# A change to a kernel

A Trainium2 kernel in Tile. Each change is traced through the code before it is run; then its result is given, and at the end why.

## The inputs

From the reference program:

~~~python
D_MODEL = 1024
BATCH = 1
SEQ = 512
DEPTH = 1
N_MEM = 256
A_HEADS = 4
A_HEAD_DIM = 64
A_V_DIM = 2 * A_HEAD_DIM
B_GROUPS = ((128, 1), (512, 4), (2048, 16))
B_HEADS_PER_GROUP = 4
B_HEAD_DIM = 128
C_HEADS = 4
C_HEAD_DIM = 128
N_BRANCHES = 3
BRANCH_WIDTH = 512
D_FF = -(-8 * D_MODEL // (3 * 256)) * 256
Q_BLOCK = 128
EPS = 1e-6
ALIBI_MAX_BIAS = 8.0
A_QK_COLS = A_HEADS * 2 * A_HEAD_DIM
A_V_COLS = A_HEADS * A_V_DIM
B_COLS = len(B_GROUPS) * B_HEADS_PER_GROUP * B_HEAD_DIM
C_Q_COLS = C_HEADS * C_HEAD_DIM
IN_SIZES = (A_QK_COLS, A_QK_COLS, A_V_COLS, B_COLS, B_COLS, B_COLS, C_Q_COLS)
D_IN = sum(IN_SIZES)
DEPTH_2 = 2
CHUNK = 64
D_MIX = D_MODEL
D_A = D_MIX // 2
D_B = D_MIX - D_A
HGRN_KDIM = 128
HGRN_HEADS = D_A // HGRN_KDIM
HGRN_VDIM = D_A // HGRN_HEADS
POOL_WINDOWS = (2, 4, 8, 16)
POOL_GROUPS = len(POOL_WINDOWS)
POOL_CH = D_B // POOL_GROUPS
D_IN_2 = 4 * D_A + D_B
D_FF_2 = ((8 * D_MODEL // 3) + 127) // 128 * 128
XA_HEADS = 4
def setup_inputs(seed=0):
    out = dict(first_inputs(seed))
    for name, value in second_inputs(seed + 1).items():
        if name != "x":
            out[name + "_2"] = value
    return out
def setup_inputs(seed=0):
    import zlib
    import numpy as np
    out = dict(_drawn_inputs(seed))
    spreads = {}
    factors = {'b_gate': 8.0,
     'a_q_norm': 4.396,
     'a_k_norm': 4.758,
     'a_lambda_k1': 8.0,
     'a_lambda_q2': 8.0,
     'a_subln': 4.902,
     'b_q_norm': 8.0,
     'b_k_norm': 8.0,
     'mem_norm': 8.0,
     'c_q_norm': 8.0,
     'c_k_norm': 8.0,
     'norm_ffn': 2.847,
     'xa_norm_2': 5.387,
     'mem_norm_2': 3.686,
     'ffn2_norm_2': 4.833}
    for name, (base, spread) in spreads.items():
        noise = np.random.default_rng([zlib.crc32(name.encode()), seed]).standard_normal(out[name].shape)
        drawn = base * np.exp(spread * noise) if base else spread * noise
        out[name] = __import__('jax').numpy.asarray(drawn.astype(out[name].dtype))
    for name, factor in factors.items():
        out[name] = (out[name] * factor).astype(out[name].dtype)
    return out
~~~

## The kernel

This version passes the check below. Parts that the changes do not touch are left out, as marked.

~~~python
from contextlib import ExitStack
import numpy as np
import concourse.bass as bass
import concourse.tile as tile
from concourse import mybir
F32 = mybir.dt.float32
F32R = mybir.dt.float32r
U32 = mybir.dt.uint32
I32 = mybir.dt.int32
U8 = mybir.dt.uint8
AF = mybir.ActivationFunctionType
ALU = mybir.AluOpType
AX = mybir.AxisListType
T, D, F, M = 512, 1024, 2816, 256
FT = F // 128
EPS = 1e-6
NEG = -1.0e30
FGROUPS = ((0, 8), (8, 8), (16, 6))
POOLW = (2, 4, 8, 16)
COLS = [
    ("norm_mix", 8), ("mem_norm", 8), ("norm_ffn", 8), ("b_gate", 24),
    ("a_q_norm", 1), ("a_k_norm", 1), ("a_subln", 1), ("b_q_norm", 1), ("b_k_norm", 1),
# ... lines 23 to 27 left out
COL = {}
NCOL = 0
# ... lines 30 to 32 left out
def wstat(w):
    k, m = w.shape
    return np.ascontiguousarray(
        w.reshape(k // 128, 128, m // 128, 128).transpose(2, 1, 0, 3)
    ).reshape(m // 128, 128, k)
def wmov(w):
    k, m = w.shape
    return np.ascontiguousarray(w.reshape(k // 128, 128, m).transpose(1, 0, 2)).reshape(128, -1)
def layout(i):
    a = {}
    perm = np.arange(T).reshape(128, 4).T.reshape(-1)
    x = i["x"][0]
    a["x"] = np.ascontiguousarray(x[perm].T).reshape(8, 128, T)
    a["mem"] = np.ascontiguousarray(i["mem"][0].T).reshape(8, 128, M)
    a["mem2"] = np.ascontiguousarray(i["mem_2"][0].T).reshape(8, 128, M)
    cols = np.zeros((128, NCOL), np.float32)
    for n, w in COLS:
        v = np.asarray(i[n], np.float32).reshape(-1)
        if v.size == 64:
            v = np.concatenate([v, v])
        cols[:, COL[n]:COL[n] + w] = v.reshape(w, 128).T
    a["cols"] = cols
    w = i["w_in"][0]
    aq, ak, av, bq, bk, bv, cq = np.split(w, np.cumsum([512, 512, 512, 1536, 1536, 1536]).tolist(), axis=1)
    units = []
    for h in range(4):
        s = slice(h * 128, h * 128 + 128)
        units.append(wmov(np.concatenate([aq[:, s], ak[:, s], av[:, s]], 1)))
    for j in range(4):
        for g in range(3):
            s = slice(g * 512 + j * 128, g * 512 + j * 128 + 128)
            units.append(wmov(np.concatenate([bq[:, s], bk[:, s], bv[:, s]], 1)))
    a["units"] = np.stack(units)
    a["wcq"] = wmov(cq)
    wm = i["w_mem_kv"][0]
    a["wck"], a["wcv"] = wmov(wm[:, :512]), wmov(wm[:, 512:])
    a["wgate"] = wstat(i["w_gate"][0])
    a["wbranch"] = np.stack([wstat(i["w_branch"][0, g]) for g in range(3)])
    a["wout"] = wstat(i["w_out"][0])
    a["w1"] = np.stack([wstat(i["w_ffn_gate"][0])] + [wstat(i[f"ffn{n}_w1_2"][l]) for l in range(2) for n in (1, 2)])
    a["w3"] = np.stack([wstat(i["w_ffn_up"][0])] + [wstat(i[f"ffn{n}_w3_2"][l]) for l in range(2) for n in (1, 2)])
    a["w2"] = np.stack([wstat(i["w_ffn_down"][0])] + [wstat(i[f"ffn{n}_w2_2"][l]) for l in range(2) for n in (1, 2)])
    wi = i["w_in_2"]
    a["wmix"] = np.stack([wstat(np.concatenate([wi[l][:, :1024], wi[l][:, 1536:]], 1)) for l in range(2)])
    a["wmixi"] = np.stack([wmov(wi[l][:, 1024:1536]) for l in range(2)])
    a["wpool"] = np.ascontiguousarray(i["pool_w_2"].transpose(0, 2, 1, 3)).reshape(2, 128, 512)
    a["wout2"] = np.stack([wstat(i["w_out_2"][l]) for l in range(2)])
    a["xwq"] = np.stack([wstat(i["xa_wq_2"][l]) for l in range(2)])
    a["xwk"] = np.stack([wstat(i["xa_wkv_2"][l][:, :1024]) for l in range(2)])
    a["xwv"] = np.stack([np.stack([wmov(i["xa_wkv_2"][l][:, 1024 + 512 * c:1536 + 512 * c]) for c in range(2)]) for l in range(2)])
    a["xwo"] = np.stack([wstat(i["xa_wo_2"][l]) for l in range(2)])
    a.update(constants())
    return a
def constants():
    s = np.arange(128)
    tok = lambda r, ss: 4 * ss + r
    delta = np.arange(-3, 4)
    dist = np.abs(4 * (s[None, None, :] - s[:, None, None]) + delta[None, :, None]).astype(np.float32)
    dist = dist.reshape(128, 896)
    ba = np.zeros((4, 128, 896), np.float32)
    for h in range(4):
        ba[h] = -(np.float32(2.0 ** (-8.0 * (h + 1) / 4)) * dist)
    bb = np.zeros((4, 128, 896 + 256), np.float32)
    ds = np.abs(s[None, :] - s[:, None])
    sl = np.exp2(-8.0 * np.arange(1, 13, dtype=np.float32) / 12).astype(np.float32)
    for j in range(4):
        bb[j][:, :896] = np.where(dist <= 64, -(sl[j] * dist), np.float32(NEG))
        d4 = (4 * ds).astype(np.float32)
        bb[j][:, 896:1024] = np.where(ds <= 64, -(sl[4 + j] * d4), np.float32(NEG))
        bb[j][:, 1024:] = np.where(ds % 4 == 0, -(sl[8 + j] * d4), np.float32(NEG))
    mk = np.zeros((128, 7, 64), np.float32)
    for n in range(7):
        h = 1 << n
        t = np.arange(128).reshape(-1, 2 * h)[:, h:].reshape(-1)
        m = (s[:, None] // (2 * h) == t[None, :] // (2 * h)) & (s[:, None] % (2 * h) < h)
        mk[:, n] = m
    ci = np.zeros((128, 64), np.float32)
    for j, w in enumerate(POOLW):
        ci[:, j * 16:(j + 1) * 16] = (np.float32(1.0) / np.minimum(np.arange(1, 17), w).astype(np.float32))[None]
    return {
        "bias_a": ba, "bias_b": bb, "masks": mk.reshape(128, 448), "cinv": ci,
        "ident": np.eye(128, dtype=np.float32),
    }
class Job:
    def __init__(self, gen):
        self.gen, self.done, self.res = gen, False, None
    def step(self):
        try:
            return next(self.gen)
        except StopIteration as e:
            self.done, self.res = True, e.value
            return 0.0
class Jobs:
    def __init__(self, tc):
        self.tc, self.queue, self.late, self.tails = tc, [], [], []
        self.due = self.since = 0.0
    def add(self, gen):
        j = Job(gen)
        self.queue.append(j)
        return j
    def defer(self, after, gen):
        j = Job(gen)
        self.late.append([after, j])
        return j
    def step(self):
        if self.late and (self.late[0][0] <= 0 or not self.queue):
            j = self.late.pop(0)[1]
            while not j.done:
                j.step()
            return 0.0
        if not self.queue:
            return None
        j = self.queue[0]
        t = j.step()
        if j.done:
            self.queue.pop(0)
        for l in self.late:
            l[0] -= t
        return t
    def pump(self, us):
        self.due += us
        while self.due > 0:
            t = self.step()
            if t is None:
                self.due = 0.0
                return
            self.due -= t
    def need(self, *jobs):
        for j in jobs:
            while not j.done:
                self.step()
    def tail(self, gen):
        j = Job(gen)
        self.tails.append(j)
        return j
    def step_tails(self):
        if self.tails:
            with self.tc.high_priority(offset=TP):
                self.tails[0].step()
            if self.tails[0].done:
                self.tails.pop(0)
    def finish(self, scale=1.0):
        while self.tails:
            self.step_tails()
            self.pump(scale)
    def weave(self, gen, scale=1.0):
        while True:
            try:
                with self.tc.high_priority(offset=HP):
                    gap = next(gen)
            except StopIteration as e:
                return e.value
            self.since += gap
            if self.since >= 1.0:
                self.since = 0.0
                self.step_tails()
            self.pump(gap * scale)
class Builder:
    def __init__(self, ctx, tc, t, out, dbg=None, plan=None):
        self.tc, self.nc, self.t, self.out, self.dbg = tc, tc.nc, t, out, dbg or {}
        p = lambda name, bufs, **k: ctx.enter_context(tc.tile_pool(name=name, bufs=bufs, **k))
        PS = bass.MemoryType.PSUM
        self.const = p("const", 1)
        self.wpool = p("wpool", 3)
        self.s4 = p("s4", S4)
        self.wk = p("wk", 2)
        self.st = p("st", 4)
        self.jobs = Jobs(tc)
        self.plan, self.used, self.fetched = plan, [], []
        self.keep = p("dram", 1, space=bass.MemoryType.DRAM).tile([2, 8, 128, 512], F32, name="keep")
        self.pmm = p("pmm", NMM, space=PS)
        self.po = p("po", NPO, space=PS)
        self.ps = p("ps", NPS, space=PS)
    def pair(self, name):
        return self.s4.tile([128, 2, 512], F32R, tag="s4", name=name)
    def f4(self, name, shape=(128, 1024)):
        return self.s4.tile(list(shape), F32, tag="s4", name=name)
    def r4(self, name, shape=(128, 1024)):
        return self.s4.tile(list(shape), F32R, tag="s4", name=name)
    def zt(self, name):
        return self.wk.tile([128, 1024], F32, tag="z", name=name, bufs=NZ)
    def ptile(self, name, shape):
        return self.wk.tile(list(shape), F32R, tag="pt", name=name, bufs=NPT)
    def f2(self, name, n=512):
        return self.wk.tile([128, 528], F32, tag="f2", name=name, bufs=NF2)[:, :n]
    def stat(self, name, n=16):
        return self.st.tile([128, n], F32, tag="stat", name=name, bufs=16)
    def astat(self, name):
        return self.st.tile([128, 16], F32, tag="astat", name=name, bufs=8)
    def bank(self, name, n=512):
        return self.pmm.tile([128, n], F32, tag="mm", name=name)
    def sbank(self, name, n=512):
        return self.ps.tile([128, n], F32, tag="ps", name=name)
    def col(self, name, i=0):
        c = COL[name] + i
        return self.cols[:, c:c + 1]
    def split(self, hi, lo, src, scale=None):
        nc = self.nc
        if scale is None:
            nc.scalar.copy(hi, src)
            nc.vector.tensor_tensor(lo, src, hi.bitcast(F32), op=ALU.subtract)
        else:
            nc.scalar.activation(hi, src, AF.Copy, scale=scale)
            nc.vector.scalar_tensor_tensor(lo, src, scale, hi.bitcast(F32), op0=ALU.mult, op1=ALU.subtract)
    def mm3(self, out, ah, al, bh, bl, start, stop):
        mm = self.nc.tensor.matmul
        mm(out, ah, bh, start=start, stop=False)
        mm(out, ah, bl, start=False, stop=False)
        mm(out, al, bh, start=False, stop=stop)
    def wload(self, name, *idx, cols=None):
        key = (name, idx, cols)
        self.used.append(key)
        if self.plan is None:
            return self.wfetch(key)
        n = len(self.used)
        assert self.plan[n - 1] == key
        while len(self.fetched) < min(n + AHEAD, len(self.plan)):
            self.fetched.append(self.wfetch(self.plan[len(self.fetched)]))
        return self.fetched[n - 1]
    def wfetch(self, key):
        name, idx, cols = key
        src = self.t[name]
        for i in idx:
            src = src[i]
        if cols:
            src = src[:, cols[0]:cols[1]]
        n = src.shape[-1]
        raw = self.wpool.tile([128, 1024], F32, tag="wraw", name="wraw", bufs=WRAW)
        hi = self.wpool.tile([128, 1024], F32R, tag="whi", name="whi", bufs=WHL)
        lo = self.wpool.tile([128, 1024], F32R, tag="wlo", name="wlo", bufs=WHL)
        self.nc.sync.dma_start(out=raw[:, :n], in_=src)
        self.split(hi[:, :n], lo[:, :n], raw[:, :n])
        return hi, lo
    def rsqrt(self, y, v, n):
        nc = self.nc
        h = self.stat("rs_h")[:, :n]
        t = self.stat("rs_t")[:, :n]
        nc.vector.tensor_scalar(h, v, -0.5, None, op0=ALU.mult)
        nc.vector.tensor_scalar(y.bitcast(U32), v.bitcast(U32), 1, None, op0=ALU.logical_shift_right)
        nc.vector.tensor_scalar(y.bitcast(I32), y.bitcast(I32), -1, 0x5F3759DF, op0=ALU.mult, op1=ALU.add)
        for _ in range(3):
            nc.vector.tensor_tensor(t, y, y, op=ALU.mult)
            nc.vector.tensor_tensor(t, t, h, op=ALU.mult)
            nc.vector.scalar_tensor_tensor(y, t, 1.5, y, op0=ALU.add, op1=ALU.mult)
    def colsum_rsqrt(self, sq, nt, ones):
        ps = self.sbank("ms")
        self.colsum(ps, 0, sq, nt, ones)
        return self.mean_rsqrt(ps, nt)[:, :nt]
    def colsum(self, ps, c, sq, nt, ones):
        for b in range(nt):
            self.nc.tensor.matmul(ps[:, c + b:c + b + 1], sq[:, b * 128:(b + 1) * 128], ones, start=True, stop=True)
    def mean_rsqrt(self, ps, n):
        v = self.stat("ms_v")[:, :n]
        self.nc.vector.tensor_scalar(v, ps[:, :n], EPS, None, op0=ALU.add)
        r = self.st.tile([128, 8], F32, tag="rt", name="rt", bufs=6)
        self.rsqrt(r[:, :n], v, n)
        return r
    def bcast(self, r, nt):
        nc = self.nc
        ps = self.sbank("bc")
        for b in range(nt):
            nc.tensor.matmul(ps[:, b * 128:(b + 1) * 128], r[:, b:b + 1].to_broadcast([128, 128]), self.ident,
                             start=True, stop=True)
        o = self.wk.tile([128, 512], F32, tag="rb", name="rb", bufs=2)
        nc.scalar.copy(o[:, :nt * 128], ps[:, :nt * 128])
        return o
    def sumsq(self, xs, n, add=None):
        nc = self.nc
        add = add or nc.gpsimd
        acc = self.f2("acc", n)
        for k in range(8):
            if k == 0:
                nc.scalar.activation(acc, xs[k], AF.Square)
            else:
                s = self.f2("sq")[:, :n]
                nc.scalar.activation(s, xs[k], AF.Square)
                add.tensor_tensor(acc, acc, s, op=ALU.add)
        return acc
    def gained(self, xs, norm, off, n=512):
        hs = []
        if n == 512:
            for k in range(8):
                h = self.pair(f"h{k}")
                self.split(h[:, 0], h[:, 1], xs[k], self.col(norm, off + k))
                hs.append((h[:, 0], h[:, 1]))
        else:
            for k in range(0, 8, 2):
                h = self.s4.tile([128, 2, 2, n], F32R, tag="s4", name=f"m{k}")
                for e in range(2):
                    self.split(h[:, e, 0], h[:, e, 1], xs[k + e], self.col(norm, off + k + e))
                    hs.append((h[:, e, 0], h[:, e, 1]))
        return hs
    def prep(self, xs, norm, off=0):
        h = self.gained(xs, norm, off)
        r = self.colsum_rsqrt(self.sumsq(xs, 512), 4, self.onesD)
        return h, r, self.bcast(r, 4)
    def gemm_fm(self, out, w, hs, order=None, base=0, start=True, stop=True):
        order = order or range(len(hs))
        wh, wl = w
        for n, k in enumerate(order):
            s = slice((base + k) * 128, (base + k + 1) * 128)
            self.mm3(out, wh[:, s], wl[:, s], hs[k][0], hs[k][1],
                     start=start and n == 0, stop=stop and n == len(order) - 1)
    def gemm_steps(self, out, w, hs, order=None, **kw):
        order = list(order or range(len(hs)))
        for n, k in enumerate(order):
            if n:
                yield out.shape[-1] * 3 / 2400
            self.gemm_fm(out, w, hs, order=[k], start=n == 0, stop=n == len(order) - 1, **kw)
    def gemm_tm(self, outs, wsrc, n, hs):
        mm = self.nc.tensor.matmul
        step = 2
        for k0 in range(0, 8, step):
            wh, wl = self.wload(*wsrc, cols=(k0 * n, (k0 + step) * n))
            for tt, o in enumerate(outs):
                for k in range(k0, k0 + step):
                    c = slice((k - k0) * n, (k - k0 + 1) * n)
                    ts = slice(tt * 128, tt * 128 + 128)
                    mm(o, hs[k][0][:, ts], wh[:, c], start=k == 0, stop=False)
                    mm(o, hs[k][0][:, ts], wl[:, c], start=False, stop=False)
                    mm(o, hs[k][1][:, ts], wh[:, c], start=False, stop=k == 7)
                yield n * step * 3 / 2400
    def load_x(self):
        xs = self.xtiles("x")
        for k in range(8):
            self.nc.sync.dma_start(out=xs[k], in_=self.t["x"][k])
        return xs
    def xtiles(self, name):
        ts = [self.f4(name, (128, 2, 512)) for _ in range(4)]
        return [ts[k // 2][:, k % 2] for k in range(8)]
    def dump(self, name, aps):
        if name in self.dbg:
            for n, ap in enumerate(aps):
                self.nc.sync.dma_start(out=self.dbg[name][n], in_=ap)
    def setup(self):
        nc, t = self.nc, self.t
        c = self.const
        self.ident = c.tile([128, 128], F32, name="ident")
        self.cols = c.tile([128, NCOL], F32, name="cols")
        nc.scalar.dma_start(out=self.cols, in_=t["cols"])
        nc.scalar.dma_start(out=self.ident, in_=t["ident"])
        self.cinv = c.tile([128, 64], F32, name="cinv")
        self.masks = c.tile([128, 576], U8, name="masks")
        self.ones = c.tile([128, 128], F32, name="ones")
        nc.vector.memset(self.ones, 1.0)
        self.onesD = c.tile([128, 1], F32, name="onesD")
        nc.vector.memset(self.onesD, 1.0 / D)
        self.ones128 = c.tile([128, 1], F32, name="ones128")
        nc.vector.memset(self.ones128, 1.0 / 128)
        self.one = self.ones[:, 0:1]
        d = c.tile([128, 48], F32, name="derived")
        self.gqa, self.gsub, self.gqb, self.gqc, self.nlam = (d[:, n:n + 1] for n in range(5))
        nc.vector.tensor_scalar(self.gqa, self.col("a_q_norm"), 64 ** -0.5, None, op0=ALU.mult)
        nc.vector.tensor_scalar(self.gsub, self.col("a_subln"), 0.8, None, op0=ALU.mult)
        nc.vector.tensor_scalar(self.gqb, self.col("b_q_norm"), 128 ** -0.5, None, op0=ALU.mult)
        nc.vector.tensor_scalar(self.gqc, self.col("c_q_norm"), 128 ** -0.5, None, op0=ALU.mult)
        self.bgh = c.tile([128, 24], F32, name="bgh")
        b = COL["b_gate"]
        nc.vector.tensor_scalar(self.bgh, self.cols[:, b:b + 24], 0.5, None, op0=ALU.mult)
        self.hnh = c.tile([128, 8], F32, name="hnh")
        b = COL["hgrn_norm_2"]
        nc.vector.tensor_scalar(self.hnh, self.cols[:, b:b + 8], 0.5, None, op0=ALU.mult)
        self.d = d
    def setup_lam(self):
        nc, d = self.nc, self.d
        l = COL["a_lambda_q1"]
        pr = d[:64, 8:10]
        nc.vector.tensor_tensor(pr[:, 0:1], self.cols[:64, l:l + 1], self.cols[:64, l + 1:l + 2], op=ALU.mult)
        nc.vector.tensor_tensor(pr[:, 1:2], self.cols[:64, l + 2:l + 3], self.cols[:64, l + 3:l + 4], op=ALU.mult)
        ps = self.sbank("lam")
        nc.tensor.matmul(ps[:, :2], self.ones[:64], pr, start=True, stop=True)
        nc.scalar.activation(d[:, 10:12], ps[:, :2], AF.Exp)
        nc.vector.tensor_scalar(self.nlam, d[:, 10:11], d[:, 11:12], 0.2, op0=ALU.subtract, op1=ALU.add)
        nc.vector.tensor_scalar(self.nlam, self.nlam, -1.0, None, op0=ALU.mult)
    def setup_lb(self):
        nc = self.nc
        nc.scalar.dma_start(out=self.cinv, in_=self.t["cinv"])
        mk = self.f2("mk", 448)
        nc.scalar.dma_start(out=mk, in_=self.t["masks"])
        nc.vector.tensor_copy(self.masks[:, :448], mk)
        nc.vector.tensor_copy(self.masks[:, 448:], self.ident)
        c = self.const.tile([128, 12, 4], F32, name="lbt")
        l = COL["lb_logits_2"]
        a0, a1 = self.cols[:, l:l + 4], self.cols[:, l + 4:l + 8]
        mx, e0, e1, s, r, lb, om, ln1, ln2, g, df, w = (c[:, n] for n in range(12))
        tt, ts, act = nc.vector.tensor_tensor, nc.vector.tensor_scalar, nc.scalar.activation
        tt(mx, a0, a1, op=ALU.max)
        tt(e0, a0, mx, op=ALU.subtract)
        tt(e1, a1, mx, op=ALU.subtract)
        act(e0, e0, AF.Exp)
        act(e1, e1, AF.Exp)
        tt(s, e0, e1, op=ALU.add)
        nc.vector.reciprocal(r, s)
        tt(e0, e0, r, op=ALU.mult)
        tt(e1, e1, r, op=ALU.mult)
        tt(lb, e0, e1, op=ALU.add)
        tt(lb, lb, e0, op=ALU.subtract)
        ts(om, lb, -1.0, 1.0, op0=ALU.mult, op1=ALU.add)
        for src, dst in ((lb, ln1), (om, ln2)):
            ts(g, src, 0.0, NEG, op0=ALU.is_le, op1=ALU.mult)
            ts(w, src, 2.0 ** -60, None, op0=ALU.max)
            act(dst, w, AF.Ln)
            tt(dst, dst, g, op=ALU.add)
        tt(df, ln2, ln1, op=ALU.subtract)
        self.om, self.lnlb, self.lnom, self.lndf = om, ln1, ln2, df
    def ffn(self, xs, idx, norm, off, rscale):
        nc = self.nc
        h, _, rb = self.prep(xs, norm, off)
        for f0, nf in FGROUPS:
            g = []
            for f in range(f0, f0 + nf):
                pg, pu = self.bank("pg"), self.bank("pu")
                self.gemm_fm(pg, self.wload("w1", idx, f), h)
                self.gemm_fm(pu, self.wload("w3", idx, f), h)
                tg, s, tu, pr = self.f2("tg"), self.f2("sg"), self.f2("tu"), self.f2("pr")
                nc.vector.tensor_tensor(tg, pg, rb, op=ALU.mult)
                nc.scalar.activation(s, tg, AF.Silu)
                nc.vector.tensor_tensor(tu, pu, rb, op=ALU.mult)
                nc.gpsimd.tensor_tensor(pr, s, tu, op=ALU.mult)
                gp = self.pair("g")
                self.split(gp[:, 0], gp[:, 1], pr)
                g.append((gp[:, 0], gp[:, 1]))
            for d in range(8):
                p = self.bank("pd")
                self.gemm_fm(p, self.wload("w2", idx, d, cols=(f0 * 128, (f0 + nf) * 128)), g)
                nc.vector.scalar_tensor_tensor(xs[d], p, rscale, xs[d], op0=ALU.mult, op1=ALU.add)
    def headnorm(self, R, nseg, w):
        nc = self.nc
        sq = self.f4("sqr")
        n = nseg * w
        nc.gpsimd.tensor_tensor(sq[:, :n], R, R, op=ALU.mult)
        v = self.stat("hn_v")[:, :nseg]
        nc.vector.tensor_reduce(v, sq[:, :n].rearrange("p (a b) -> p a b", a=nseg), axis=AX.X, op=ALU.add)
        nc.vector.tensor_scalar(v, v, 1.0 / w, EPS, op0=ALU.mult, op1=ALU.add)
        f = self.stat("hn_f")[:, :nseg]
        self.rsqrt(f, v, nseg)
        r3 = R.rearrange("p (a b) -> p a b", a=nseg)
        nc.vector.tensor_tensor(r3, r3, f[:, :, None].to_broadcast([128, nseg, w]), op=ALU.mult)
    def unit(self, u, h, r, gq, gk, seg, whole=False):
        nc = self.nc
        b = [self.bank("pu", 384) for _ in range(4)]
        yield from self.gemm_tm(b, ("units", u), 384, h)
        R = self.f4("R", (128, 4, 256))
        v = self.wk.tile([128, 512], F32, tag="vf", name="vf", bufs=NVF) if whole else self.pair("v")
# ... lines 477 to 503 left out
    def unit_res(self, job):
        self.jobs.need(job)
        late, v = job.res
        self.jobs.need(late)
        return late.res[0], late.res[1], v
# ... lines 509 to 529 left out
    def staged(self, n, *stages):
        for t in range(n + len(stages) - 1):
            for i in range(len(stages) - 1, -1, -1):
                if 0 <= t - i < n:
                    yield stages[i](t - i)
    def attn_a(self, hd, u):
# ... lines 536 to 539 left out
        po = self.po.tile([128, 512], F32, tag="po", name="po")
# ... lines 541 to 561 left out
        def turn(r):
            z = zs.pop(r)
            if r % 2 == 0:
                pts[r // 2] = self.ptile("pt", (128, 2, 4, 256))
            pt, c = pts[r // 2], slice(r % 2 * 128, r % 2 * 128 + 128)
            tr = self.sbank("tr")
            for kt in range(4):
                ks = slice(kt * 128, kt * 128 + 128)
                nc.tensor.transpose(tr[:, ks], z[:, ks], self.ident)
            self.split(pt[:, 0, :, c], pt[:, 1, :, c], tr.rearrange("p (a b) -> p a b", a=4))
            return 1.0
        def pv(r):
            if r % 2 == 0:
                return 0.0
            qs = slice((r - 1) * 128, (r + 1) * 128)
            pt = pts.pop(r // 2)
            for kt in range(4):
                ks = slice(kt * 128, kt * 128 + 128)
                self.mm3(po[:, qs], v[:, 0, ks], v[:, 1, ks], pt[:, 0, kt], pt[:, 1, kt], kt == 0, kt == 3)
            return 1.0
        yield from self.staged(4, scores, turn, pv)
        return self.jobs.tail(self.unit_rms_fm([po], "oa", [self.gsub]))
    def attn_b(self, j, us):
        nc = self.nc
# ... lines 586 to 589 left out
        po = self.po.tile([128, 512], F32, tag="po", name="po")
# ... lines 591 to 611 left out
        def turn(r):
# ... lines 613 to 616 left out
            p2 = p2s[r] = self.wk.tile([128, 256], F32, tag="pt2", name="pt2", bufs=3)
# ... lines 618 to 640 left out
        yield from self.staged(4, scores, turn, pv)
        o = self.pair("ob")
        self.split(o[:, 0], o[:, 1], po)
        return o[:, 0], o[:, 1]
    def attn_mem(self, score, pvs, sc=None):
# ... lines 646 to 669 left out
        def tail():
# ... lines 671 to 678 left out
            for vt in pvs:
                po = self.po.tile([128, 512], F32, tag="po", name="po")
                for mt in range(2):
                    self.mm3(po, vt[mt][0], vt[mt][1], pt[:, 0, mt], pt[:, 1, mt], mt == 0, mt == 1)
                o = self.pair("om")
                self.split(o[:, 0], o[:, 1], po)
                outs.append((o[:, 0], o[:, 1]))
            return outs
        return self.jobs.tail(tail())
    def load_mem(self, src):
        ms = []
        for k in range(0, 8, 4):
            m = self.f4("mem", (128, 4, 256))
            for e in range(4):
                self.nc.sync.dma_start(out=m[:, e], in_=src[k + e])
                ms.append(m[:, e])
        return ms
    def gate_pre(self, g, d, h, rb, th):
        pg = self.bank("pg")
        wg = self.wload("wgate", g * 8 + d)
        yield from self.gemm_steps(pg, wg, h)
        tg = self.f2("tg")
        self.nc.vector.tensor_tensor(tg, pg, rb, op=ALU.mult)
        self.nc.scalar.activation(th, tg, AF.Tanh, bias=self.bgh[:, g * 8 + d:g * 8 + d + 1], scale=0.5)
        yield 0.64
# ... lines 704 to 718 left out
    def block1(self):
# ... lines 720 to 727 left out
        K = self.f4("K", (128, 2, 512))
# ... lines 729 to 756 left out
        for e in range(2):
            R = self.f4("Rq", (128, 2, 512))
# ... lines 759 to 767 left out
        def attn_c(i):
# ... lines 769 to 775 left out
            def score(out, qt):
                qs = slice(qt * 128, qt * 128 + 128)
                self.mm3(out, cq[:, 0, qs], cq[:, 1, qs], kp[:, 0, ko:ko + 256], kp[:, 1, ko:ko + 256], True, True)
            vs = slice(i * 128, i * 128 + 128)
            return (yield from self.attn_mem(score, [[(v[:, 0, vs], v[:, 1, vs]) for v in cv]]))
        oc, oa, ob = [], [], []
        jc = [J.weave(attn_c(i), GC) for i in range(4)]
        acc = [self.f4("acc", (128, 2, 512)) for _ in range(4)]
# ... lines 784 to 786 left out
        for n in range(4):
# ... lines 788 to 796 left out
            gates(2, 2 * n + 1, oc, True)
            oa.append(J.weave(self.attn_a(n, u), GA))
        ubs[2] = unit_b(2)
        ths, ga, pre = [], iter(range(8)), iter(range(8))
        def th_next():
            d = next(pre)
            if d % 2 == 0:
                self.tp = self.f4("th", (128, 2, 512))
            ths.append(self.tp[:, d % 2])
            J.add(self.gate_pre(1, d, h, rb, ths[d]))
        for j in range(4):
            if j == 0:
                J.finish(GA)
                oa = [a.res[0] for a in oa]
            for _ in range((3, 2, 3, 0)[j]):
                gates(0, next(ga), oa, False)
            if j == 3:
                th_next()
# ... lines 815 to 819 left out
            else:
                for _ in range(4):
                    th_next()
            ob.append(J.weave(self.attn_b(j, us), GB))
        self.dump("oa", [a[0].bitcast(F32) for a in oa])
        self.dump("ob", [a[0].bitcast(F32) for a in ob])
        self.dump("oc", [a[0].bitcast(F32) for a in oc])
        ah = []
        for d in range(8):
            J.need(gates(1, d, ob, False, ths[d] if d < len(ths) else None))
            p = self.pair("ah")
            self.split(p[:, 0], p[:, 1], acc[d // 2][:, d % 2])
            ah.append((p[:, 0], p[:, 1]))
        xn = self.xtiles("xn")
        for d in range(8):
            xo = self.f2("xo")
            nc.sync.dma_start(out=xo, in_=t["x"][d])
            p = self.bank("po")
            self.gemm_fm(p, self.wload("wout", d), ah)
            v = lambda a: a.rearrange("p (r s) -> p r s", r=4)
            nc.vector.scalar_tensor_tensor(xn[d].rearrange("p (s r) -> p r s", r=4), v(p), 0.5, v(xo),
                                           op0=ALU.mult, op1=ALU.add)
        return xn
    def mix(self, xs, l):
# ... lines 844 to 848 left out
        Q = [self.f4("Q") for _ in range(2)]
        Z = [self.f4("Z") for _ in range(2)]
        P = [None, None]
# ... lines 852 to 856 left out
        L = [self.f4("L") for _ in range(2)]
        K = [self.f4("K") for _ in range(2)]
# ... lines 859 to 866 left out
        P = Z
        for e in range(2):
            act(K[e], K[e], AF.Exp, scale=-1.0)
        if l == 1:
# ... lines 871 to 876 left out
            for e, c, s, n in hs:
                nc.vector.tensor_scalar(P[e][:, s], P[e][:, s], self.lnom[:, n:n + 1], self.lnlb[:, n:n + 1],
                                        op0=ALU.add, op1=ALU.max)
                nc.vector.tensor_scalar(K[e][:, s], K[e][:, s], self.om[:, n:n + 1], None, op0=ALU.mult)
            for e in range(2):
                tt(P[e], P[e], L[e], op=ALU.add)
        J = self.jobs
        V, G, ob = [None] * 2, [None] * 2, [None] * 4
        def values():
            b = [self.bank("pi") for _ in range(4)]
            yield from self.gemm_tm(b, ("wmixi", l), 512, h)
            for n in range(4):
                if n % 2 == 0:
                    V[n // 2] = self.f4("V", (128, 2, 512))
                nc.scalar.mul(V[n // 2][:, n % 2], b[n], r[:, n:n + 1])
        def gate(m):
            if m % 2 == 0:
                G[m // 2] = self.f4("G")
            p = self.bank("pg")
            wg = self.wload("wmix", l, 8 + m)
            yield from self.gemm_steps(p, wg, h)
            tg, th = self.f2("tg"), self.f2("th")
            tt(tg, p, rb, op=ALU.mult)
            act(th, tg, AF.Tanh, scale=0.5)
            stt(G[m // 2][:, (m % 2) * 512:(m % 2 + 1) * 512], th, 1.0, tg, op0=ALU.add, op1=ALU.mult)
            yield 0.64
# ... lines 903 to 906 left out
        def pool(j):
# ... lines 908 to 928 left out
            def late():
                p = self.bank("pp")
                ws = slice(j * 128, j * 128 + 128)
                self.mm3(p, wp[:, 0, ws], wp[:, 1, ws], yp[:, 0], yp[:, 1], True, True)
                o = self.pair("ob")
                self.split(o[:, 0], o[:, 1], p, self.col("pool_scale_2", l * 4 + j))
                ob[j] = (o[:, 0], o[:, 1])
                yield 0.7
            return J.defer(8.0, late())
# ... lines 938 to 946 left out
        jkv = J.add(self.mem_kv(l, jm))
        oa = []
        for e in range(2):
            oa.append(J.weave(self.hgrn(e, Q[e], K[e], P[e], V, G, l, jv, jg), GH))
        return oa, ob, jkv
    def mix_out(self, oa, ob, l):
        nc, J = self.nc, self.jobs
        pre = []
        def begin():
            for d in range(NPRE):
                p, w = self.bank("pd"), self.wload("wout2", l, d)
                pre.append((p, w))
                for c in range(0, 4, 2):
                    self.gemm_fm(p, w, [None] * 4 + ob, order=(4 + c, 5 + c), start=c == 0, stop=False)
                    yield 1.3
        J.add(begin())
        J.finish(GF)
        J.need(*J.queue)
        o = [a for j in oa for a in j.res] + ob
        xs = self.xtiles("x")
        for d in range(8):
# ... lines 968 to 979 left out
    def hgrn(self, e, q, k, P, V, Gs, l, jv, jg):
        nc = self.nc
        act, tt = nc.scalar.activation, nc.vector.tensor_tensor
        S = self.f4("S")
        nc.gpsimd.memset(S, 0.0)
        AT = self.zt("AT").rearrange("p (a b) -> p a b", a=8)
# ... lines 986 to 998 left out
        def halves(a, hs):
            v = a.rearrange("p (g c) -> p g c", c=2 * hs)
            return v[:, :, :hs], v[:, :, hs:]
        X = self.f4("X1", (128, 1, 512)), self.f4("X2", (128, 2, 512))
        for n in range(9):
# ... lines 1004 to 1017 left out
            if n < 8:
                G_ = 1024 // (2 * hs)
                nc.gpsimd.tensor_tensor(Sl, Sl, Pr[:, :, hs - 1:hs].to_broadcast([128, G_, hs]), op=ALU.add)
                tt(Pr, Pr, Pl[:, :, hs - 1:hs].to_broadcast([128, G_, hs]), op=ALU.add)
            ps = self.sbank("lv")
            if n < 7:
                for b in range(8):
                    c = slice(b * 64, b * 64 + 64)
                    mm(ps[:, c], ks[:, b * 128:b * 128 + 128], eq[:, c])
                    yield 1 / 8
                at = AT.rearrange("p a (g c) -> p a g c", c=2 * hs)[:, :, :, hs:]
                mk = self.masks[:, None, n * 64:(n + 1) * 64].to_broadcast([128, 8, 64])
                nc.vector.copy_predicated(at, mk.rearrange("p a (g c) -> p a g c", c=hs),
                                          ps.rearrange("p (a g c) -> p a g c", a=8, c=hs))
            elif n == 7:
                for b in range(4):
                    s = slice(b * 128, b * 128 + 128)
                    mm(ps[:, s], ek[:, s], eq[:, s])
                    yield 1 / 4
                nc.scalar.copy(X[0][:, 0], ps)
            else:
                for c in range(2):
                    if c:
                        ps = self.sbank("lv")
                    for b in range(2):
                        s, ts = slice(c * 256 + b * 128, c * 256 + b * 128 + 128), slice(c * 256, c * 256 + 256)
                        mm(ps[:, b * 256:(b + 1) * 256], ek[:, s], eq[:, ts])
                        yield 1 / 4
                    nc.scalar.copy(X[1][:, c], ps)
        def tail():
            self.jobs.need(jv)
            pos = [self.po.tile([128, 512], F32, tag="po", name="po"), self.sbank("po1")]
            for c, po in enumerate(pos):
                vs = slice((2 * e + c) * 128, (2 * e + c + 1) * 128)
                for b in range(4):
                    bs = slice(b * 128, b * 128 + 128)
                    x1 = slice((2 * c + b // 2) * 128, (2 * c + b // 2 + 1) * 128)
                    src = [(b, AT[:, 4 * c + b])]
                    if b % 2:
                        src.append((b - 1, X[0][:, 0, x1]))
                    if b >= 2:
                        for n in range(2):
                            src.append((n, X[1][:, c, n * 256 + (b - 2) * 128:n * 256 + (b - 1) * 128]))
                    for n, (sb, a) in enumerate(src):
                        nc.tensor.matmul(po[:, bs], V[sb // 2][:, sb % 2, vs], a, start=n == 0, stop=n == len(src) - 1)
            n = l * 4 + 2 * e
            self.jobs.need(*jg[2 * e:2 * e + 2])
            return (yield from self.unit_rms_fm(pos, "oh", [self.hnh[:, n + c:n + c + 1] for c in range(2)],
                                                [Gs[e][:, c * 512:(c + 1) * 512] for c in range(2)]))
        return self.jobs.tail(tail())
    def mem_stats(self):
        nc = self.nc
        mem = self.load_mem(self.t["mem2"])
        r = self.colsum_rsqrt(self.sumsq(mem, M), 2, self.onesD)
        self.rm2 = self.const.tile([128, 2], F32, name="rm2")
        nc.vector.tensor_copy(self.rm2, r[:, :2])
        self.rmb2 = self.const.tile([128, 256], F32, name="rmb2")
        nc.vector.tensor_copy(self.rmb2, self.bcast(r, 2)[:, :256])
    def mem_prep(self, l):
        mem = self.load_mem(self.t["mem2"])
        yield 0.0
        return self.gained(mem, "mem_norm_2", l * 8, M)
    def mem_kv(self, l, jm):
        nc, t = self.nc, self.t
        mg = jm.res
        ks = []
        for m in range(8):
            if m % 2 == 0:
                kp = self.pair("xk")
            p = self.bank("pk", 256)
            wk = self.wload("xwk", l, m)
            yield from self.gemm_steps(p, wk, mg)
            tk = self.f2("tk", 256)
            nc.vector.tensor_tensor(tk, p, self.rmb2, op=ALU.mult)
            c = slice((m % 2) * 256, (m % 2) * 256 + 256)
            self.split(kp[:, 0, c], kp[:, 1, c], tk)
            ks.append((kp[:, 0, c], kp[:, 1, c]))
            yield 0.32
        vs = [[None, None], [None, None]]
        for c in range(2):
            b = [self.bank("pv") for _ in range(2)]
            yield from self.gemm_tm(b, ("xwv", l, c), 512, mg)
            for mt in range(2):
                v = self.pair("xv")
                self.split(v[:, 0], v[:, 1], b[mt], self.rm2[:, mt:mt + 1])
                vs[mt][c] = v
        return ks, vs
    def xattn(self, xs, kv, l):
        nc, t = self.nc, self.t
        ks, vs = kv
        h = self.gained(xs, "xa_norm_2", l * 8)
        r = self.colsum_rsqrt(self.sumsq(xs, 512), 4, self.onesD)
        sc = self.st.tile([128, 4], F32, tag="sc", name="sc", bufs=2)
        nc.vector.tensor_scalar(sc, r, 1.0 / 16, None, op0=ALU.mult)
        J = self.jobs
        def query(m):
            p = self.bank("pq")
            wq = self.wload("xwq", l, m)
            yield from self.gemm_steps(p, wq, h)
            q = self.pair("xq")
            self.split(q[:, 0], q[:, 1], p)
            yield 0.64
            return q
        jq = [J.add(query(m)) for m in range(8)]
        J.pump(15.0)
        os = []
        for i in range(4):
            J.need(*jq[2 * i:2 * i + 2])
            qs = [j.res for j in jq[2 * i:2 * i + 2]]
            def score(out, qt, qs=qs, i=i):
                s = slice(qt * 128, qt * 128 + 128)
                for c in range(2):
                    self.mm3(out, qs[c][:, 0, s], qs[c][:, 1, s], ks[2 * i + c][0], ks[2 * i + c][1], c == 0, c == 1)
            pvs = []
            for c in range(2):
                o = slice((i % 2) * 256 + c * 128, (i % 2) * 256 + c * 128 + 128)
                pvs.append([(vs[mt][i // 2][:, 0, o], vs[mt][i // 2][:, 1, o]) for mt in range(2)])
            os.append(J.weave(self.attn_mem(score, pvs, sc), GX))
        J.finish()
        os = [o for j in os for o in j.res]
        for d in range(8):
            p = self.bank("pd")
            self.gemm_fm(p, self.wload("xwo", l, d), os)
            nc.vector.tensor_tensor(xs[d], p, xs[d], op=ALU.add)
    def final(self, xs):
        nc = self.nc
        r = self.colsum_rsqrt(self.sumsq(xs, 512), 4, self.onesD)
        rb = self.bcast(r, 4)
        for k in range(8):
            y = self.f2("y")
            nc.vector.scalar_tensor_tensor(y, xs[k], self.col("final_norm_2", k), rb, op0=ALU.mult, op1=ALU.mult)
            nc.sync.dma_start(out=self.out[k], in_=y)
    def run(self, phases="all"):
        self.setup()
        if phases in ("all", "b1"):
            xs = self.block1()
        else:
            xs = self.load_x()
        self.setup_lb()
        self.mem_stats()
        self.dump("x1", xs)
        if phases == "b1":
            return self.final(xs)
        self.ffn(xs, 0, "norm_ffn", 0, 1.0)
        self.dump("x2", xs)
        if phases == "ffn":
            return self.final(xs)
        for l in range(2):
            self.ffn(xs, 1 + 2 * l, "ffn1_norm_2", l * 8, 0.5)
            self.dump(f"f1_{l}", xs)
            oa, ob, jkv = self.mix(xs, l)
            xs = self.mix_out(oa, ob, l)
            self.dump(f"mix_{l}", xs)
            self.xattn(xs, jkv.res, l)
            self.dump(f"xa_{l}", xs)
            self.ffn(xs, 2 + 2 * l, "ffn2_norm_2", l * 8, 0.5)
            self.dump(f"f2_{l}", xs)
        self.final(xs)
S4 = 27
NVF = 4
NZ = 3
NPT = 2
NF2 = 7
WRAW = 3
WHL = 3
AHEAD = 3
NMM, NPS, NPO = 4, 3, 1
TL = True
JM = 7
HP, TP = 0, 0
NPRE, GF = 3, 2.0
H0, H1 = 1.0, 1.0
GA, GB, GC, GH, GX = 3, 3.5, 1.5, 5, 2.5
class Planned(Exception):
    pass
def build(nc, arrays, phases="all", dbg=()):
    import concourse.bacc as bacc
    def trace(nc, plan):
        t = {}
        for n, a in arrays.items():
            t[n] = nc.dram_tensor(f"in_{n}_dram", a.shape, mybir.dt.from_np(a.dtype), kind="ExternalInput").ap()
        out = nc.dram_tensor("out_0_dram", (8, 128, T), F32, kind="ExternalOutput").ap()
        dt = {n: nc.dram_tensor(f"dbg_{n}", (k, 128, T), F32, kind="ExternalOutput").ap() for n, k in dbg}
        with tile.TileContext(nc, schedule_with_timeline_sim=TL) as tc, ExitStack() as ctx:
            b = Builder(ctx, tc, t, out, dt, plan)
            b.run(phases)
            if plan is None:
                raise Planned(b.used)
    try:
        trace(bacc.Bacc("TRN2", target_bir_lowering=False, num_devices=1), None)
    except Planned as e:
        plan = e.args[0]
    trace(nc, plan)
def kernel(**inputs):
    import concourse.bacc as bacc
    from concourse.bass_utils import run_bass_kernel_spmd
    arrays = layout({k: np.asarray(v) for k, v in inputs.items()})
    nc = bacc.Bacc("TRN2", target_bir_lowering=False, num_devices=1)
    build(nc, arrays)
    res = run_bass_kernel_spmd(nc, [{f"in_{n}_dram": a for n, a in arrays.items()}], core_ids=[0])
    o = res.results[0]["out_0_dram"]
    return np.ascontiguousarray(o.reshape(D, T).T).reshape(1, T, D)
~~~

## The check

Each version is built for the chip and then run in the instruction-level simulator with its race detector on. The run must end, and the outputs must be finite and agree with the reference within bounds. A version can fail by a data race, a semaphore race, a deadlock, NaN or inf, wrong values, a read of memory that it has not written, or a refusal by the build. The simulator fills memory that was never written with NaN and refuses most reads of bytes that still belong to an earlier tile. Tile gives a tile its slot at its first write; tiles of one tag take their slots in the order in which the code first writes them, while other ready work may be reordered; a deadlock over slots is found when the kernel is built.

## Change 1, to the kernel above

~~~diff
--- before.py
+++ after.py
@@ -194,7 +194,7 @@
         PS = bass.MemoryType.PSUM
         self.const = p("const", 1)
         self.wpool = p("wpool", 3)
-        self.s4 = p("s4", S4)
+        self.s4 = p("s4", 1)
         self.wk = p("wk", 2)
         self.st = p("st", 4)
         self.jobs = Jobs(tc)
@@ -204,11 +204,12 @@
         self.po = p("po", NPO, space=PS)
         self.ps = p("ps", NPS, space=PS)
     def pair(self, name):
-        return self.s4.tile([128, 2, 512], F32R, tag="s4", name=name)
+        return self.slot(name, (128, 2, 512), F32R)
+    def slot(self, name, shape, dtype):
+        tag = TAGS.get(name, "s4")
+        return self.s4.tile(list(shape), dtype, tag=tag, name=name, bufs=SLOTS[tag])
     def f4(self, name, shape=(128, 1024)):
-        return self.s4.tile(list(shape), F32, tag="s4", name=name)
-    def r4(self, name, shape=(128, 1024)):
-        return self.s4.tile(list(shape), F32R, tag="s4", name=name)
+        return self.slot(name, shape, F32)
     def zt(self, name):
         return self.wk.tile([128, 1024], F32, tag="z", name=name, bufs=NZ)
     def ptile(self, name, shape):
@@ -317,7 +318,7 @@
                 hs.append((h[:, 0], h[:, 1]))
         else:
             for k in range(0, 8, 2):
-                h = self.s4.tile([128, 2, 2, n], F32R, tag="s4", name=f"m{k}")
+                h = self.slot(f"m{k}", (128, 2, 2, n), F32R)
                 for e in range(2):
                     self.split(h[:, e, 0], h[:, e, 1], xs[k + e], self.col(norm, off + k + e))
                     hs.append((h[:, e, 0], h[:, e, 1]))
@@ -1173,11 +1174,13 @@
             self.ffn(xs, 2 + 2 * l, "ffn2_norm_2", l * 8, 0.5)
             self.dump(f"f2_{l}", xs)
         self.final(xs)
-S4 = 27
-NVF = 4
+S4, SO, SR = 20, 8, 2
+SLOTS = {"s4": S4, "o": SO, "r": SR}
+TAGS = dict.fromkeys(("oa", "ob", "om", "oh", "g"), "o") | dict.fromkeys(("R", "sqr", "xq"), "r")
+NVF = 3
 NZ = 3
-NPT = 2
-NF2 = 7
+NPT = 1
+NF2 = 6
 WRAW = 3
 WHL = 3
 AHEAD = 3
~~~

### Trace

1. The diff, hunk by hunk.
   - `self.s4 = p("s4", 1)`: the pool default drops from 27 to 1.
   - `pair` and `f4` now go through `slot`, which maps a name to a tag and passes `bufs=SLOTS[tag]`. `r4` is deleted.
   - `gained`, for n=256: `m{k}` goes through `slot` with shape (128,2,2,256).
   - Constants: tag `s4` has 20 slots. Tag `o` has 8, for oa, ob, om, oh and g. Tag `r` has 2, for R, sqr and xq. NVF goes 4→3, NPT 2→1, NF2 7→6.
   - No matmul, semaphore, PSUM tag or index changes.

2. Space. Before, s4 took 27 × 4096 = 110592 B per partition. After, 30 × 4096 = 122880 B, which is 12288 more. One `vf` less gives back 512 × 4 = 2048. One `pt` less gives back 2 × 4 × 256 × 4 = 8192. One `f2` less gives back 528 × 4 = 2112. The net is 12288 − 12352 = −64 B, so the total falls. Each tag's largest printed tile is 4 KiB.

3. Naming. Does any printed tile fall to the default of one buffer? `slot` always passes `bufs`, and `gained` was converted. `TAGS.get(name, "s4")` catches K, Rq, acc, th, xk, xv, h0 and the rest. "G" and "g" are different keys. No printed line calls `r4` or allocates from `self.s4` except through `slot`. Left-out lines cannot be checked for this. Dtypes are still F32R in `pair` and F32 in `f4`, so matmul operands keep their types.

4. Tag `o` in `ffn`. FGROUPS sizes are 8, 8 and 6. The first group writes g0..g7 into eight slots. The eight `pd` GEMMs read all of them. Group two's first `gp` then waits for those GEMMs, which stand earlier in the code and need only mm banks, weights and xs. At the change to the third group, six more slots follow the same pattern. No cycle.

5. Tag `o` in `block1`. Four om come first (one `vt` list per `attn_c`), then four oa, which makes 8. ob0 needs an oc slot. The last oc reader is `gates(2, 7, oc, True)`, called before the last `attn_a` and before `unit_b(2)`. If gates and units go through the FIFO queue, the gates are traced ahead of `unit_b(2)`, which attn_b needs. The bodies of `gates` and `unit_b` are left out. Even if traced later, those gate matmuls read oc, not ob, so they can become ready while ob0 waits. ob1..ob3 take the other oc slots; oa stays until `gates(0, …)`, eight calls in all by j=2. Demand is 8.

6. Tag `o` in layer two. `mix` makes four ob in `pool`. `hgrn` makes two results for each of two e, presumably the oh; the allocating line is in `unit_rms_fm`, left out. That is 8. `mix_out` reads them all, then `xattn` makes 4 heads × 2 = 8 om, read by the xwo GEMMs. The next FFN's g waits only for those. Exact fit.

7. Tag `r` in `xattn`, the sharpest squeeze: eight xq over two slots. One query costs 8 steps of 512 × 3 / 2400 = 0.64, so 5.12. `J.pump(15.0)` traces 24 steps, writing xq0, xq1 and xq2 before any score is traced. xq2 must wait for xq0, whose readers are the head 0 scores, later in the code. Is that a cycle? Head 0 needs `jq[0:2]`, ks and score banks; `score` reads `qs[c]` for xq0 and xq1 only. It needs neither xq2 nor a `pq` bank. While xq2 waits, pq2..pq5 can fill the four mm banks, and head 0 draws no mm bank in any printed line. Ready score work may pass the waiting split, so xq0 is released. Middle: head 1 needs xq2 and xq3, which reuse the slots of xq0 and xq1. Last: xq6 and xq7 follow xq4 and xq5. Every edge runs from a lower head to a higher one. It costs overlap.

8. Tag `r` in `unit`. `headnorm` uses R and one sqr, which makes two. Could another unit's R take the second slot before the first unit's sqr? If headnorm ran inside the deferred `late`, the order R1, R2, sqr1 would be a true cycle: sqr1 would wait for R1 or R2, and R1 would wait for the work after sqr1. If headnorm runs in the unit before deferral, the order is R1, sqr1, R2, sqr2, and sqr2 waits only for R1's deferred reads, which do not need sqr2. The deciding lines are left out, so the question stays as a residual risk and gives no finding.

9. NPT = 1 in `attn_a`. `staged` runs later stages first. At t=1 turn(0) writes pt0, and at t=2 turn(1) fills it. At t=3 pv(1) reads it before turn(2) first writes pt1, and at t=5 pv(3) reads pt1. One buffer serves one head.

10. NPT = 1 across heads. Memory tails run FIFO, one at a time. The last memory tail could still hold pt when `attn_a(0)` starts. A cycle through the single `po` needs attn_a's po written in code before that tail's po. Before pv(1), the weave passes scores(0), turn(0), scores(1), turn(1) and scores(2), and `step_tails` runs whenever the summed gap reaches 1.0; each turn alone gives 1.0. The printed part of the tail's `for vt in pvs` has no yield. The tail's other yields and its pt allocation are left out, so the margin is plausible but not countable.

11. Tag `s4` at 20. FFN: xs 4 + h 8 = 12. `xattn`: xs 4 + h 8 + xk 4 + xv 4 = 20, exactly full, with xq and om now elsewhere. There mem and mg are read only by finished jobs, since `J.need(*J.queue)` precedes the new xs. In `mix`, `mix_out` takes no xs argument, so old xs need not stay through hgrn. Not counting left-out lines, h 8 + Q, K, Z 6 + V 2 + G 2 + S 1 = 19. X1 makes 20. X2's copy comes after the level products from Q, K and P, and these can free first for e=0. Pool and memory tiles sit in partly left-out code. In `block1` the old 27 also carried oc/oa/ob and R/sqr; with ten slots moved out, 20 replaces 17 at that joint peak.

12. NF2 = 6 and NVF = 3. An FFN step holds tg, sg, tu and pr: four f2. `sumsq` holds acc and rotating sq. Six cover these. The count of live vf lies in left-out unit and attention code.

13. Weighing. No printed line gives a race, uninitialised read, changed value or space refusal. The main live failure is a slot deadlock found at build, through R and sqr, vf or pt ordering in unseen lines, or through tag `s4`. The riskiest printed access is xq2 into xq0's slot; it closes because `score` binds `qs=qs` to its own head's two tiles. The forecast is a pass.

Verdict before the run: it passes the check (chance of passing: 72 in 100).

### Result

The version passed the check.

## Why change 1 passed

A near version deadlocked:

~~~text
DeadlockException: Deadlock detected!
Tile ah_6181 (needed by I-6182, InstTensorCopy from kernel.py::233) is waiting for a slot of tag 'o' of pool 's4' (bufs=5); all of that tag's slots are held by ah_6056, ah_6081, ah_6106, ah_6131, ah_6156.
Tile whi_6312 (needed by I-6315, InstTensorCopy from kernel.py::233) is waiting for a slot of tag 'whi' (without tag= or offset=, a tile's tag is its name) of pool 'wpool' (bufs=3); all of that tag's slots are held by whi_6221, whi_6247, whi_6281.
[cut]
~~~

From that version to this one:

~~~diff
--- before.py
+++ after.py
@@ -1175,11 +1175,11 @@
             self.dump(f"f2_{l}", xs)
         self.final(xs)
-S4, SO, SR = 20, 5, 3
+S4, SO, SR = 20, 8, 2
 SLOTS = {"s4": S4, "o": SO, "r": SR}
-TAGS = dict.fromkeys(("oa", "ob", "om", "oh", "g", "ah"), "o") | dict.fromkeys(("R", "sqr"), "r")
+TAGS = dict.fromkeys(("oa", "ob", "om", "oh", "g"), "o") | dict.fromkeys(("R", "sqr", "xq"), "r")
 NVF = 3
 NZ = 3
 NPT = 1
-NF2 = 7
+NF2 = 6
 WRAW = 3
 WHL = 3
~~~

The deciding rule, that a tile keeps its slot until its last reader has run, is read off the message's list of holders; the head count comes from the code. The place where the near version broke is `block1`'s output projection. `ah.append((p[:, 0], p[:, 1]))` collects eight pairs, and every `self.gemm_fm(p, self.wload("wout", d), ah)` reads all eight. No pair can be released before the eighth is written.

The near version listed `"ah"` for tag `o` and gave that tag 5 slots. Its message shows exactly this: ah_6181, the sixth, waits while five ah tiles hold every slot. The `whi` wait is likely a consequence, as fetched weights stay held by GEMMs that lack the missing pairs.

Here `TAGS` omits `"ah"`, so `TAGS.get(name, "s4")` sends it to 20 slots. Eight ah, four acc and at most four th make at most 16. Any h that the left-out `gates` body still reads comes on top, but acc and th are spent pair by pair as the ah are written, and xn follows. The pass shows that 20 is enough. Tag `o` with 8 also fits the largest FFN group: `FGROUPS` has eight g, all read by each `pd` GEMM. With 5 slots that loop would jam too (not run).

Two slots for xq hold because head i's `score` reads only its own two tiles.

On a chip. No chip run of this version is shown, and a pass in the simulator leaves that open.

The trace in hindsight. The forecast was right, but no step counts ah, the tile that deadlocked the near version. Steps 4 to 7 close g, the other tag `o` tiles and xq soundly; step 5 leans on left-out `gates`, and step 6 on left-out `unit_rms_fm`.

Step 7, "`J.pump(15.0)` traces 24 steps": with no carried `due` it is 26, 24 paying 0.64 and two finishing calls returning 0.0. xq0 to xq2 are still written.

Step 11, "Pool and memory tiles sit in partly left-out code": `load_mem`, `mem_prep` and `mem_kv` are printed; their two mem, four m, four xk and four xv are missing from the sum of 19.

Steps 8, 10 and 12 rested on left-out lines; the pass settles their R/sqr, pt, po and vf slot doubts for this build.

To carry over. When tiles of one shared tag are split over several smaller tags, count for each tag the tiles that a single consumer reads together, as the eight ah under each wout GEMM, and check that the tag has at least that many slots besides whatever else is still live in it.
